# A change to a kernel

A Trainium2 kernel in raw Bass. Each change is traced through the code before it is run; then its result is given, and at the end why.

## The inputs

From the reference program:

~~~python
D_MODEL = 2048
BATCH = 1
SEQ = 256
DEPTH = 1
ATTN_WIDTH = D_MODEL // 2
ATTN_HEAD_DIM = 128
N_ATTN_HEADS = ATTN_WIDTH // ATTN_HEAD_DIM
SSM_WIDTH = D_MODEL - ATTN_WIDTH
SSM_HEAD_DIM = 64
N_SSM_HEADS = SSM_WIDTH // SSM_HEAD_DIM
N_SSM_GROUPS = 2
SSM_HEADS_PER_GROUP = N_SSM_HEADS // N_SSM_GROUPS
D_STATE = 128
SSM_CONV = 4
SSM_CHUNK = 256
SSM_CONV_CH = SSM_WIDTH + 2 * N_SSM_GROUPS * D_STATE
MOBA_BLOCK = 256
MOBA_TOPK = 3
MOBA_Q_CHUNK = 32
REL_BUCKETS = 32
REL_MAX_DIST = 128
FFN_DIM = 5632
FFN_CONV = 3
IN_COLS = 3 * ATTN_WIDTH + 2 * SSM_WIDTH + 2 * N_SSM_GROUPS * D_STATE + N_SSM_HEADS
EPS = 1e-6
GRID_W = 64
MEM_LEN = 256
NA_HEADS = 8
NA_HEAD_DIM = 128
NA_WIDTH = NA_HEADS * NA_HEAD_DIM
NA_ROWS_MAX = 8
NA_COLS = 16
MLA_HEADS = 8
MLA_Q_RANK = 512
MLA_KV_RANK = 256
MLA_NOPE_DIM = 128
MLA_ROPE_DIM = 64
MLA_V_DIM = 128
MLA_QK_DIM = MLA_NOPE_DIM + MLA_ROPE_DIM
MLA_WIDTH = MLA_HEADS * MLA_V_DIM
ROPE_THETA = 10000.0
Q_BLOCK = 128
X_HEADS = 4
def setup_inputs(seed=0):
    out = dict(first_inputs(seed))
    for name, value in second_inputs(seed + 1).items():
        if name != "x":
            out[name + "_2"] = value
    return out
def setup_inputs(seed=0):
    import zlib
    import numpy as np
    out = dict(_drawn_inputs(seed))
    spreads = {}
    factors = {'norm_mix_g': 2.761,
     'conv_ssm_b': 8.0,
     'd_skip': 4.111,
     'ssm_norm_g': 3.47,
     'norm_ffn_g': 3.278,
     'conv_ffn_b': 8.0,
     'ln_mix_2': 2.926,
     'q_norm_2': 8.0,
     'kv_norm_2': 4.916,
     'na_out_norm_2': 5.122,
     'mla_out_norm_2': 5.479,
     'ln_mem_2': 8.0,
     'mem_norm_2': 8.0,
     'ln_ffn_2': 5.037,
     'final_norm_2': 2.789}
    for name, (base, spread) in spreads.items():
        noise = np.random.default_rng([zlib.crc32(name.encode()), seed]).standard_normal(out[name].shape)
        drawn = base * np.exp(spread * noise) if base else spread * noise
        out[name] = __import__('jax').numpy.asarray(drawn.astype(out[name].dtype))
    for name, factor in factors.items():
        out[name] = (out[name] * factor).astype(out[name].dtype)
    return out
~~~

## The kernel

This version passes the check below. Parts that the changes do not touch are left out, as marked.

~~~python
from contextlib import ExitStack
import numpy as np
import concourse.bass as bass
from concourse import mybir
F32 = mybir.dt.float32
F32R = mybir.dt.float32r
I32 = mybir.dt.int32
ALU = mybir.AluOpType
ACT = mybir.ActivationFunctionType
AX_X = mybir.AxisListType.X
P = 128
D = 2048
S = 256
FF = 5632
FC = FF // P
EPS = 1e-6
MASKED = -3.0e38
TILE = 2048
HALF = TILE // 2
RAW = 4
SLOTS = 4
# ... lines 22 to 27 left out
STREAM = [("xk", 16), ("xv", 16), ("xs", 8), ("dt", 1), ("bz", 12), ("qkv", 24), ("wb", 8), ("wa", 8), ("up", 88), ("down", 44),
# ... lines 29 to 35 left out
H0 = {k: 2 * v for k, v in T0.items()}
GROUPS = [("msum", 1), ("xk", 4), ("xv", 4), ("xs", 2), ("dt", 1), ("bz", 3), ("qkv", 6), ("wb", 4), ("wa", 4), ("up", 22), ("down", 2),
          ("win2", 8), ("uq", 3), ("rot", 1), ("ukv", 4), ("wa2", 4),
          ("wb2", 4), ("xq", 4), ("xo", 4), ("gu", 22), ("down2", 2)]
G0, _g = {}, 0
for _name, _n in GROUPS:
    G0[_name] = _g
# ... lines 43 to 87 left out
    return TMP0[name]
K0 = {"mem": 0, "mix": 4, "ffn": 8, "lnmix": 12, "qkv": 20}
NORM = {_n: _i + 1 for _i, _n in enumerate(["mem", "mix", "mixs", "moba", "ffn", "lnmix", "qkv", "na", "mla"])}
def win2_group(g):
# ... lines 92 to 97 stand in the diff
BESIDE2 = {**{_i: [H0["win2"] + 56 + _i] for _i in range(8)},
           8: [H0["uq"], H0["uq"] + 1], 9: [H0["uq"] + 2, H0["uq"] + 3], 10: [H0["uq"] + 4, H0["uq"] + 5],
           11: ["rot", H0["ukv"]], **{_i: [H0["ukv"] + _i - 11] for _i in range(12, 18)},
           18: [H0["wa2"] + 3], 19: [H0["wa2"] + 4], 20: [H0["wa2"] + 5, H0["wa2"] + 6],
# ... lines 102 to 115 left out
def block_program(nc, stream, ada, xT, memT, vecs, consts, onehot, relb, rpb_dram, fin_row, out, rel_small,
                  rel_dram, k_dram, v_dram):
    ctx = ExitStack()
    with ctx:
        def sb(name, shape, dt=F32):
            return ctx.enter_context(nc.sbuf_tensor(name, shape, dt))
        def sem(name):
            return ctx.enter_context(nc.semaphore(name))
        raw = sb("raw", [P, RAW, TILE])
        w_hi = sb("w_hi", [P, SLOTS, HALF], F32R)
        w_lo = sb("w_lo", [P, SLOTS, HALF], F32R)
        res = sb("res", [P, 16, S])
        a_both = sb("a_both", [P, 16, 2, S], F32R)
        a_hi, a_lo = a_both[:, :, 0, :], a_both[:, :, 1, :]
        arena = sb("arena", [P, 15 * 1024])
        with nc.sbuf_tensor("work", [P, 4096], F32) as work, nc.sbuf_tensor("rstd", [P, 3 * S], F32) as rstd:
# ... lines 132 to 136 left out
        ones_r, after_r = sb("ones_r", [P, P], F32R), sb("after_r", [P, P], F32R)
        vec = sb("vec", [P, NVEC])
        con = sb("con", [P, NCONST])
        ones = sb("ones", [P, P])
        mod = sb("mod", [P, 6, 16])
        small = sb("small", [P, 64])
# ... lines 143 to 161 left out
        bias = work[:, 0:1024].rearrange("p (r n) -> p r n", r=2)
# ... lines 163 to 168 left out
        ps = ctx.enter_context(nc.psum_tensor("ps", [P, 8, 512], F32))
# ... lines 170 to 181 left out
        fin_ln = small[:, 48:64]
        fin_sq, fin_v, fin_u, fin_y = small[:, 48:56], small[:, 56:58], small[:, 58:60], small[:, 60:62]
        def mem_scaled(k):
            return ps[:, 4 + (k + 2) % 4, :].rearrange("p (c t) -> p c t", t=S)
        def res_tok(q):
            return res[:, 4 * q:4 * q + 4, :].rearrange("p (t c) n -> p t (c n)", t=2)
        def tok(i, t):
            return small[:, 40 + 4 * i + t:41 + 4 * i + t]
        tok_v, tok_u = small[:, 16:18], small[:, 18:20]
        TOKENS = {"na": small[:, 20:22], "mla": small[:, 22:24], "lnmem": small[:, 24:26], "lnffn": small[:, 40:42]}
# ... lines 192 to 203 left out
        def sq2(k, n=4):
            return sq[:, k % 2, 0:n * S].rearrange("p (c t) -> p c t", t=S)
# ... lines 206 to 231 left out
        ones_ready = sem("ones_ready")
        ada_used, ada_summed, mod_ready = sem("ada_used"), sem("ada_summed"), sem("mod_ready")
        dve_step, quarter_ready = sem("dve_step"), sem("quarter_ready")
# ... lines 235 to 256 left out
        out_ready, out_scaled, out_own, s_out = sem("out_ready"), sem("out_scaled"), sem("out_own"), sem("s_out")
        s_gain, rt_ready, rt_copied = sem("s_gain"), sem("rt_ready"), sem("rt_copied")
        tok_done, last_y, fsq_ready, fin_ready = sem("tok_done"), sem("last_y"), sem("fsq_ready"), sem("fin_ready")
        sq2_ready, sq2_done = sem("sq2_ready"), sem("sq2_done")
# ... lines 261 to 266 stand in the diff
        taps_ready = sem("taps_ready")
        fg_ready, hsq_ready = sem("fg_ready"), sem("hsq_ready")
        staged_turned = sem("staged_turned")
        ckv_high, ckv_low = sem("ckv_high"), sem("ckv_low")
# ... lines 271 to 273 left out
        def const(name, a=0, b=None):
            width = dict(CONST)[name]
            return con[:, C0[name] + a:C0[name] + (width if b is None else b)]
        def acc(G):
# ... lines 278 to 283 stand in the diff
            return ps[:, 4 * (g % 2) + 2:4 * (g % 2) + 4, :].rearrange("p b (c t) -> p (b c) t", t=S)
        def acc_tok(G):
            return ps[:, 2 * (G % 2):2 * (G % 2) + 2, :]
        def acc_b(c):
# ... lines 288 to 291 left out
        def head_out(u, chunks):
            if chunks == 1:
                return ps[:, 6 + u % 2:7 + u % 2, 0:S]
            return acc(u)[:, 0:chunks, :]
# ... lines 296 to 305 left out
        def _(sp):
# ... lines 307 to 338 left out
            for t in range(4, T0["up"]):
# ... lines 340 to 344 left out
                if 14 <= t < 18:
                    q = t - 14
                    sp.dma_start(res[:, 4 * q:4 * q + 4, :], xT[:, 4 * q:4 * q + 4, :]).then_inc(s_res[q], 16)
# ... lines 348 to 391 left out
        def _(pool):
            pool.memset(ones[:, :], 1.0).then_inc(ones_ready, 1)
# ... lines 394 to 403 left out
        def _(act):
            def hi(h, base):
# ... lines 406 to 412 left out
                if h is not None or base >= SLOTS:
                    act.wait_ge(half_used, n - SLOTS + 1)
# ... lines 415 to 425 left out
            def square2(k, src, n=4):
                if k >= 2:
                    act.wait_ge(sq2_done, k - 1)
                act.activation(sq2(k, n), src, ACT.Square).then_inc(sq2_ready, 1)
            def res_quad(q):
                return res[:, 4 * q:4 * q + 4, :]
            def operand(name, q, at, free):
# ... lines 433 to 435 left out
                act.copy(a_hi[:, at:at + 4, :], tmp_of(k)).then_inc(ah_ready, 1)
# ... lines 437 to 444 left out
            def exp_head(u):
                act.wait_ge(max_ready, u + 1)
                src = logit[:, u % 2, :] if u < 16 else ps[:, 4 + u % 2, :]
                for qt in range(2):
                    ins = act.activation(prob[:, u % 2, keys(u, qt)], src[:, keys(u, qt)],
                                         ACT.Exp, bias=small[:, 4 * (u % 2) + qt:4 * (u % 2) + qt + 1],
                                         scale=1.0 if u < 16 else 192 ** -0.5,
# ... lines 452 to 461 left out
            def head_operand(u, queries, at, gain, free):
                act.wait_ge(o_ready, u + 1)
                o = ps[:, 6 + u % 2, 0:S]
                act.activation(queries, o, ACT.Square).then_inc(hsq_ready, 1)
                act.wait_ge(half_used, free)
                act.activation(a_hi[:, at, :], o, ACT.Copy, scale=gain).then_inc(ah_ready, 1)
# ... lines 468 to 471 left out
            act.activation(small[:, 16:32], col("c", 0, 16), ACT.Silu).then_inc(c_ready, 1)
# ... lines 473 to 496 left out
            def mix_operand(q):
# ... lines 498 to 500 left out
                for j in range(4):
                    c = 4 * q + j
                    ins = act.activation(t[:, j, :], t[:, j, :], ACT.Identity, bias=mod[:, 1, c:c + 1],
                                         scale=mod[:, 0, c:c + 1])
# ... lines 505 to 554 left out
            def first_taps(name, g, j, par):
                act.wait_ge(half_used, H0[name] + 8 * g + 8)
                for c in range(4):
                    act.activation(conv[:, par, c, :], acc(G0[name] + g)[:, c, :], ACT.Identity,
                                   scale=col("cs_w", 4 * (4 * j + c) + 3), bias=col("cs_b", 4 * j + c))\
# ... lines 560 to 582 left out
            act.activation(dts[:, 3, 0:16], col("alog", 0, 16), ACT.Exp).then_inc(dt_exp, 1)
            his(hb + 16, 3)
            for j in range(2):
# ... lines 586 to 589 left out
                act.activation(z_r[:, 4 * j:4 * j + 4, :], acc(G), ACT.Silu).then_inc(evac[G % 2], 1)
# ... lines 591 to 594 left out
            def qkv_out(g):
# ... lines 596 to 602 left out
                if g < 4:
                    act.copy(region(0, 16)[:, 4 * g:4 * g + 4, :], acc(G)).then_inc(evac[G % 2], 1)
# ... lines 605 to 607 left out
            def mixs_high(q):
                act.wait_ge(y_scaled, q + 1)
                act.wait_ge(half_used, hq + 46 + 2 * q)
                act.copy(a_hi[:, 8 + 4 * q:12 + 4 * q, :], z_r[:, 4 * q:4 * q + 4, :]).then_inc(ah_ready, 1)
# ... lines 612 to 626 left out
            def segment_in(h):
# ... lines 628 to 630 left out
                for r, row in ((seg_hi, 4), (seg_lo, 5)):
                    act.activation(r[:, h % 2, 0:S], tri, ACT.Copy, scale=dts[:, row, h:h + 1])
                    ins = act.activation(r[:, h % 2, S:S + P], tri[:, 0:P], ACT.Copy, scale=dts[:, row, 16 + h:17 + h])
                ins.then_inc(seg_ready, 1)
            act.preload_act_table_set("natural_log_exp_and_others")
            act.copy(ones_r[:, :], ones[:, :])
# ... lines 637 to 646 left out
            for h in range(STATE_HEADS):
                act.wait_ge(seg_summed, h + 1)
                e = ps[:, 6 + h % 2, 0:384]
                act.activation(e, e, ACT.Exp).then_inc(decay_ready, 1)
# ... lines 651 to 657 left out
            for q in range(2):
                act.wait_ge(y_done, 4 * q + 4)
                act.activation(xs_r[:, 4 * q:4 * q + 4, :], z_r[:, 4 * q:4 * q + 4, :], ACT.Square).then_inc(zsq_ready, 1)
# ... lines 661 to 663 left out
            act.activation(rows2, ps[:, 6, :], ACT.Ln, scale=1.0 / 512, bias=small[:, 36:37]).then_inc(log_ready, 1)
            act.wait_ge(log_ready, 1)
            act.activation(rows2, rows2, ACT.Exp, scale=-0.5).then_inc(root_ready, 1)
# ... lines 667 to 679 left out
            beside(moba_until(15), H0["wa"])
# ... lines 681 to 688 left out
            ha, hu = H0["wa"], H0["up"]
            his(ha + 3, 1)
            for q in range(3):
                his(ha + 4 + 4 * q, 4)
                residual_ready("wa")(q)
                square2(K0["ffn"] + q, res_quad(q))
# ... lines 695 to 703 stand in the diff
            act.activation(row_b, ps[:, 4, 0:S], ACT.Ln, scale=1.0 / D, bias=small[:, 36:37]).then_inc(log_ready, 1)
            act.wait_ge(log_ready, 2)
            act.activation(row_a, row_b, ACT.Exp, scale=-0.5).then_inc(root_ready, 1)
            for c in range(16):
# ... lines 708 to 710 left out
                act.activation(a_hi[:, c, :], ffn_pair(c // 2)[:, c % 2, :], ACT.Identity, bias=mod[:, 4, c:c + 1])\
# ... lines 712 to 716 left out
            def hidden_high(name, n):
# ... lines 718 to 722 left out
                act.copy(a_hi[:, a:a + 4, :], hidden[:, 4 * quad:4 * quad + 4, :]).then_inc(hs_ready, 1)
# ... lines 724 to 749 left out
            def with_gain(name, q, gain):
# ... lines 751 to 753 left out
                gained(tmp_of(k), res[:, 4 * q:4 * q + 4, :], gain).then_inc(tmp_ready, 1)
# ... lines 755 to 758 left out
            def fin_squares(q):
                square2(K0["lnmix"] + 2 * q, res_quad(q))
                act.wait_ge(sq2_ready, K0["lnmix"] + 2 * q + 1)
                gained(res_quad(q), res_quad(q), lambda j: col("fin_g", 4 * q + j)).then_inc(fg_ready, 1)
                act.wait_ge(fg_ready, q + 1)
                square2(K0["lnmix"] + 2 * q + 1, res_quad(q))
# ... lines 765 to 785 left out
            act.wait_ge(sq2_ready, K0["qkv"] + 1)
            gained(ckv_r[:, 0:4, :], ckv_r[:, 0:4, :], lambda j: col("q_g", j)).then_inc(tmp_ready, 1)
            his(hw2 + 18, 3)
            def res_turned(q):
# ... lines 790 to 792 left out
                for t in range(2):
                    ins = act.activation(res_tok(q)[:, t, :], ps[:, 4 + 2 * t, :], ACT.Copy, scale=small[:, 42 + t:43 + t])
# ... lines 795 to 808 left out
            act.wait_ge(sq2_ready, K0["qkv"] + 2)
# ... lines 810 to 833 left out
            def side(i):
                if i == 4:
                    act.wait_ge(tmp_ready, t_qkv + 1)
                    act.wait_ge(half_used, hw2 + 60)
                    act.copy(a_hi[:, 8:12, :], ckv_r[:, 0:4, :]).then_inc(ckv_high, 1)
                if i == 7:
                    act.wait_ge(tmp_ready, t_qkv + 2)
                    act.wait_ge(half_used, hw2 + 63)
                    act.copy(a_hi[:, 12:14, :], ckv_r[:, 4:6, :]).then_inc(ckv_high, 1)
                if i in (14, 15):
# ... lines 844 to 848 left out
                    for t in range(2):
                        ins = act.activation(v2_r[:, t, 512 * j:512 * j + 512], acc_tok(G)[:, t, :], ACT.Copy,
                                             scale=tok(1, t))
# ... lines 852 to 888 left out
            def turned_high(name, q, free):
                act.wait_ge(quad_turned, (4 if name == "lnffn" else 0) + q + 1)
                act.wait_ge(half_used, free)
                gained(a_hi[:, 4 * q:4 * q + 4, :], quad_turned_at(q), lambda j: col(name + "_g", 4 * q + j)).then_inc(ah_ready, 1)
# ... lines 893 to 912 left out
            def exp_x(u):
                act.wait_ge(max_ready, u + 1)
                for qt in range(2):
                    ins = act.activation(prob[:, u % 2, qt * S:(qt + 1) * S], ps[:, 4, qt * S:(qt + 1) * S],
                                         ACT.Exp, bias=small[:, 4 * (u % 2) + qt:4 * (u % 2) + qt + 1],
                                         scale=512 ** -0.5,
                                         accum_out=small[:, 8 + 4 * (u % 2) + qt:9 + 4 * (u % 2) + qt])
# ... lines 920 to 927 left out
            def xo_high(q, src):
                act.wait_ge(half_used, hx + 26 + 2 * q)
                act.copy(a_hi[:, 4 * q:4 * q + 4, :], src).then_inc(ah_ready, 1)
# ... lines 931 to 972 left out
            def gate_silu(g, i=None):
                halves = hg + 8 * g + 8
                act.wait_ge(half_used, halves if i is None else i * 16 + halves)
                for t in range(2):
                    ins = act.activation(conv[:, g % 2, t, :], acc_tok(G0["gu"] + g)[:, t, 0:S], ACT.Silu,
                                         scale=tok(0, t))
# ... lines 979 to 1001 left out
            def fin2_square(q, t):
                at = 2048 + q % 2 * 1024 + 512 * t
                act.activation(work[:, at:at + 512], res_tok(q)[:, t, :], ACT.Square,
                               accum_out=fin_sq[:, 4 * t + q:4 * t + q + 1]).then_inc(fsq_ready, 1)
            def fin2_last(t):
                for q in range(2, 4):
                    act.wait_ge(last_y, 2 * t + q - 1)
# ... lines 1009 to 1014 stand in the diff
                    act.activation(y, y, ACT.Copy, scale=fin_y[:, t:t + 1]).then_inc(out_scaled if q == 0 else out_own, 1)
                act.wait_ge(out_own, t + 1)
                act.dma_start(out[t * P:(t + 1) * P, 512:1024], res_tok(1)[:, t, :]).then_inc(s_out, 16)
            def fin2_between(n):
                if n in (14, 17):
                    q = (n - 14) // 3
# ... lines 1021 to 1026 stand in the diff
                fin2_scaled(t)
        @block.tensor
        def _(pe):
            def wait_half(h, i=None, step=0):
                pe.wait_ge(lo_ready, h + 1 if i is None else i * step + (h + 1))
            def wait_high(h, i=None, step=0):
                pe.wait_ge(hi_ready, h + 1 if i is None else i * step + (h + 1))
            def half_T(h, out4, c0, first, last, chunks=4, i=None, step=0):
# ... lines 1035 to 1037 left out
                for k in range(2):
                    for f in range(chunks):
                        o, w = out4[:, f, :], cols(k, f)
                        pe.matmul(o, w_hi[:, h % SLOTS, w], a_hi[:, c0 + k, :], start=first and k == 0 and f % 2 == 0,
                                  stop=False, skip_group_check=True)
                        pe.matmul(o, w_hi[:, h % SLOTS, w], a_lo[:, c0 + k, :], start=False, stop=False,
                                  skip_group_check=True)
                wait_half(h, i, step)
                for k in range(2):
                    for f in range(chunks):
                        mm = pe.matmul(out4[:, f, :], w_lo[:, h % SLOTS, cols(k, f)], a_hi[:, c0 + k, :], start=False,
                                       stop=last and k == 1, skip_group_check=True)
                mm.then_inc(half_used, 1)
            def half_chunks(h, out2, c0, first, last, chunks_ready):
                wait_high(h)
                for k in range(2):
                    w = slice(k * 512, k * 512 + 512)
                    pe.wait_ge(fh_ready, chunks_ready + k)
                    for t in range(2):
                        pe.matmul(out2[:, t, :], a_hi[:, c0 + k, t * P:(t + 1) * P], w_hi[:, h % SLOTS, w],
                                  start=first and k == 0, stop=False, skip_group_check=True)
                    pe.wait_ge(fl_ready, chunks_ready + k)
                    for t in range(2):
                        pe.matmul(out2[:, t, :], a_lo[:, c0 + k, t * P:(t + 1) * P], w_hi[:, h % SLOTS, w],
                                  start=False, stop=False, skip_group_check=True)
                wait_half(h)
                for k in range(2):
                    w = slice(k * 512, k * 512 + 512)
                    for t in range(2):
                        mm = pe.matmul(out2[:, t, :], a_hi[:, c0 + k, t * P:(t + 1) * P], w_lo[:, h % SLOTS, w],
                                       start=False, stop=last and k == 1, skip_group_check=True)
                mm.then_inc(half_used, 1)
            def half_two(h, g, c0, first, last, i=None, step=0):
# ... lines 1071 to 1073 left out
                for k in range(2):
                    for f in range(4):
                        pe.matmul(acc_two(g)[:, f], w_hi[:, h % SLOTS, cols(k, f)], a_both[:, c0 + k],
                                  start=first and k == 0, stop=False, skip_group_check=True)
                wait_half(h, i, step)
                for k in range(2):
                    for f in range(4):
                        mm = pe.matmul(acc_two(g)[:, f, 0, :], w_lo[:, h % SLOTS, cols(k, f)],
                                       a_hi[:, c0 + k, :], start=False, stop=last and k == 1, skip_group_check=True)
                mm.then_inc(half_used, 1)
            def half_N(h, out2, c0, first, last, i=None, step=0):
                wait_high(h, i, step)
                for k in range(2):
                    for t in range(2):
                        w, a = slice(k * 512, k * 512 + 512), slice(t * P, (t + 1) * P)
                        pe.matmul(out2[:, t, :], a_hi[:, c0 + k, a], w_hi[:, h % SLOTS, w],
                                  start=first and k == 0, stop=False, skip_group_check=True)
                        pe.matmul(out2[:, t, :], a_lo[:, c0 + k, a], w_hi[:, h % SLOTS, w],
                                  start=False, stop=False, skip_group_check=True)
                wait_half(h, i, step)
                for k in range(2):
                    for t in range(2):
                        w, a = slice(k * 512, k * 512 + 512), slice(t * P, (t + 1) * P)
                        mm = pe.matmul(out2[:, t, :], a_hi[:, c0 + k, a], w_lo[:, h % SLOTS, w],
                                       start=False, stop=last and k == 1, skip_group_check=True)
                mm.then_inc(half_used, 1)
            def group_up(g, i=None):
                G, h0 = G0["up"] + g, H0["up"] + 8 * g
# ... lines 1102 to 1107 left out
            def group(kind, G, h0, al=None, i=None, chunks=4):
                n = G // 2
                pe.wait_ge(evac[G % 2], n if i is None else i + n) if (i is not None or n) else None
                for s in range(8):
                    if al is not None and s % 2 == 0:
                        al_quad(al + s // 2 + 1)
                    if kind == "T":
                        half_T(h0 + s, acc(G), 2 * s, s == 0, s == 7, chunks, i, 16)
# ... lines 1116 to 1130 left out
            def half_of(kind, name, n, per=8, c0=0, al=None):
# ... lines 1132 to 1137 left out
                if kind == "T":
                    half_T(h, acc(G), c0 + 2 * s, s == 0, s == per - 1)
                else:
                    half_N(h, acc_tok(G), c0 + 2 * s, s == 0, s == per - 1)
            def ada_sum(s, bank=7, at=0):
# ... lines 1143 to 1146 left out
                for r in range(4):
                    mm = pe.matmul(ps[32 * r:32 * r + 32, bank, at:at + 16], const("fold"), blocks[:, r, :],
                                   start=True, stop=True, skip_group_check=True)
                mm.then_inc(ada_summed, 1)
            def row_sums(name, *sums_):
                pe.wait_ge(r_ready, NORM[name])
                for o, parts in sums_:
                    for k, r in enumerate(parts):
                        mm = pe.matmul(o, ones[:, :], r, start=k == 0, stop=k == len(parts) - 1,
                                       skip_group_check=True)
                mm.then_inc(r_summed, 1)
            def token_sums(name, o, part_):
                pe.wait_ge(r_ready, NORM[name])
                for t in range(2):
                    mm = pe.matmul(o[:, t:t + 1], part_[:, t * P:(t + 1) * P], ones[:, 0:1], start=True, stop=True,
                                   skip_group_check=True)
                mm.then_inc(r_summed, 1)
            def transposed(src, o):
                for t in range(2):
# ... lines 1166 to 1171 stand in the diff
                    pe.wait_ge(rel_landed, 32)
                    pe.matmul(ps[0:8, 1, 0:S], tab_rel, tab_hot[:, 0:S],
                              start=True, stop=True).then_inc(rel_ps, 1)
                if n == 8:
                    pe.wait_ge(ones_ready, 1)
# ... lines 1177 to 1179 left out
                if n == 40:
                    pe.wait_ge(s_const, 16)
                    pe.wait_ge(row_ready, 1)
# ... lines 1183 to 1201 left out
            for k in range(16):
                w = slice(k * 16, (k + 1) * 16)
                pe.matmul(o, w_hi[:, h % 4, w], a_hi[:, k, :], start=k == 0, stop=False, skip_group_check=True)
                pe.matmul(o, w_hi[:, h % 4, w], a_lo[:, k, :], start=False, stop=False, skip_group_check=True)
                mm = pe.matmul(o, w_lo[:, h % SLOTS, w], a_hi[:, k, :], start=False, stop=k == 15,
                               skip_group_check=True)
# ... lines 1208 to 1241 left out
            for g in range(2):
                pe.matmul(ps[:, 4 + g, 0:S], bc_r[:, g, 0:P], bc_r[:, 2 + g, :], start=True, stop=True,
                          skip_group_check=True)
                pe.matmul(ps[:, 4 + g, S:S + P], bc_r[:, g, P:S], bc_r[:, 2 + g, P:S], start=True,
                          stop=True, skip_group_check=True).then_inc(gram_ready, 1)
            def segment(h):
# ... lines 1248 to 1253 left out
                for k, r in enumerate((seg_hi, seg_lo)):
                    pe.matmul(o[:, 0:S + P], after_r[:, :], r[:, h % 2, :], start=k == 0, stop=False, skip_group_check=True)
                for k, r in enumerate((seg_hi, seg_lo)):
                    mm = pe.matmul(o[:, P:S], ones_r[:, :], r[:, h % 2, S:S + P], start=False, stop=k == 1,
                                   skip_group_check=True)
# ... lines 1259 to 1285 left out
            def scores(u):
# ... lines 1287 to 1295 left out
                for qt in range(2):
                    o = ps[:, 4 + u % 2, keys(u, qt)]
                    a = slice(qt * P, (qt + 1) * P)
                    if u < 16:
                        mm = pe.matmul(o, q_r[:, h, a], k_r[:, h, 0:seen(u, qt)], start=True, stop=True,
                                       skip_group_check=True)
                    else:
                        pe.matmul(o, qn_r[:, h, a], kn_r[:, h, :], start=True, stop=False, skip_group_check=True)
                        mm = pe.matmul(o, ckv_r[:, h // 2, a], ckv_r[:, 6 + h % 2, :], start=False, stop=True,
                                       skip_group_check=True)
# ... lines 1306 to 1326 left out
            def values(u):
# ... lines 1328 to 1333 left out
                for kt in range(2):
                    n = P if u < 8 and kt else S
                    mm = pe.matmul(o[:, S - n:S], v[:, kt, h * P:(h + 1) * P], probT[:, u % 2, kt * S:kt * S + n],
                                   start=kt == 0, stop=kt == 1, skip_group_check=True)
# ... lines 1338 to 1357 left out
            beside(moba_until(15) + 3, H0["wa"])
            for n in range(12):
                if n < 4:
                    al_quad(moba_at(2 * n + 1) + 1)
                half_of("T", "wa", n, 4, 0)
            G = G0["wa"] + 3
            pe.wait_ge(evac[G % 2], G // 2)
            for p in range(2):
                for s in range(4):
# ... lines 1367 to 1377 stand in the diff
                            mm = pe.matmul(o, w_lo[:, h % SLOTS, w], a_hi[:, c, :], start=False, stop=c == 7,
                                           skip_group_check=True)
                    if p == 1:
# ... lines 1381 to 1384 left out
            pe.wait_ge(row_ready, 2)
            pe.wait_ge(r_ready, NORM["ffn"])
            for k in range(3):
                pe.matmul(ps[:, 4, 0:S], ones[:, :], early(k), start=k == 0, stop=False, skip_group_check=True)
            for p in range(2):
                if p:
# ... lines 1391 to 1400 stand in the diff
            with pe.Fori(0, 9) as i:
                for g in range(2, 4):
                    group_up(g, i)
            group_up(20)
            for s in range(8):
                if s == 0:
                    G = G0["up"] + 21
                    pe.wait_ge(evac[G % 2], G // 2)
                if s == 6:
                    G = G0["up"] + 20
                    pe.wait_ge(evac[G % 2], G // 2 + 1)
                    ada_sum(5, 0)
                half_N(H0["up"] + 168 + s, acc_up(21), 2 * s, s == 0, s == 7)
            def down(name, hs0):
# ... lines 1415 to 1437 left out
                def last_step(n):
                    pe.wait_ge(hl_ready, hs0 + n + 1)
                    for t in range(2):
                        a = slice(t * P, (t + 1) * P)
                        for s in range(4):
# ... lines 1443 to 1446 left out
                            for k in range(2):
                                w = slice(k * 512, k * 512 + 512)
                                pe.matmul(o, a_hi[:, c0 + k, a], w_hi[:, h % SLOTS, w], start=False, stop=False,
                                          skip_group_check=True)
                                pe.matmul(o, a_lo[:, c0 + k, a], w_hi[:, h % SLOTS, w], start=False, stop=False,
                                          skip_group_check=True)
                                mm = pe.matmul(o, a_hi[:, c0 + k, a], w_lo[:, h % SLOTS, w], start=False,
                                               stop=s % 2 == 1 and k == 1, skip_group_check=True)
# ... lines 1455 to 1499 left out
            def rotate(G, chunks):
                pe.wait_ge(evac[G % 2], G // 2)
                for j, c in enumerate(chunks):
                    mm = pe.matmul(acc(G)[:, j, :], const("rot"), ckv_r[:, c, :], start=True, stop=True,
                                   skip_group_check=True)
# ... lines 1505 to 1512 left out
            pe.wait_ge(row_ready, 3)
# ... lines 1514 to 1529 left out
            pe.matmul(ps[:, 5, 0:S], const("rot"), ckv_r[:, 6, :], start=True, stop=True,
                      skip_group_check=True).then_inc(rot_ready, 1)
# ... lines 1532 to 1537 left out
            pe.wait_ge(row_ready, 4)
# ... lines 1539 to 1582 left out
            for u in range(8, 24):
# ... lines 1584 to 1589 left out
                if u == 18:
                    pe.wait_ge(row_ready, 5)
# ... lines 1592 to 1663 left out
        def _(dve):
            linked = [0]
            def link(ins):
                linked[0] += 1
                ins.then_inc(dve_step, 1)
            def settle(extra=None):
                dve.wait_ge(dve_step, linked[0] if extra is None else extra + linked[0])
# ... lines 1671 to 1774 left out
            def add_up(k, dst, n=4):
                dve.wait_ge(sq2_ready, k + 1)
                dve.tensor_reduce(dst, sq2(k, n).rearrange("p c t -> p t c"), AX_X, ALU.add).then_inc(sq2_done, 1)
            def joined(k, first, dst):
                dve.wait_ge(sq2_done, k + 1)
                dve.tensor_reduce(dst, first.rearrange("p (c t) -> p t c", t=S), AX_X, ALU.add).then_inc(r_ready, 1)
# ... lines 1781 to 1789 left out
            def res_quad(q):
                return res[:, 4 * q:4 * q + 4, :]
# ... lines 1792 to 1834 left out
            def out_rows(dst, G, row, halves, n=4):
                dve.wait_ge(half_used, halves)
                dve.tensor_tensor(dst, acc(G)[:, 0:n, :], over_chunks(row, n), ALU.mult).then_inc(evac[G % 2], 1)
# ... lines 1838 to 1881 left out
            def heads_sum(n, src, dst):
                dve.wait_ge(hsq_ready, n)
                dve.tensor_reduce(dst, src.rearrange("p c t -> p t c"), AX_X, ALU.add).then_inc(r_ready, 1)
# ... lines 1885 to 1895 left out
            def hidden_low(hs0, n):
                dve.wait_ge(hs_ready, hs0 + n + 1)
                quad, a = n % 11, operand_at("down" if hs0 == 0 else "down2", n)
                dve.tensor_tensor(a_lo[:, a:a + 4, :], hidden[:, 4 * quad:4 * quad + 4, :],
                                  a_hi[:, a:a + 4, :].bitcast(F32), ALU.subtract).then_inc(hl_ready, 1)
# ... lines 1901 to 1959 left out
            dve.engine_nop().then_inc(row_ready, 1)
# ... lines 1961 to 2085 left out
            for q in range(2):
                dve.wait_ge(zsq_ready, q + 1)
                link(dve.tensor_reduce(early(q), xs_r[:, 4 * q:4 * q + 4, :].rearrange("p c t -> p t c"), AX_X,
# ... lines 2089 to 2093 left out
            link(dve.tensor_scalar(u, ps[:, 6, :], 1.0 / 512, EPS, ALU.mult, ALU.add))
# ... lines 2095 to 2112 left out
            def residual_part(name, q, gate):
                G = G0[name] + q
                residual(q, acc(G), H0[name] + 4 * q + 4, evac[G % 2], gate)
# ... lines 2116 to 2142 left out
            dve.engine_nop().then_inc(row_ready, 1)
            residual_part("wb", 3, 2)
            ada_rows(156)
            def wa_out(q, a, b):
                G = G0["wa"] + q
                if q == 3 and a == 0:
                    dve.wait_ge(wa_pair, 1)
# ... lines 2150 to 2160 stand in the diff
                wa_out(q, 0, 4).then_inc(evac[G % 2], 1)
                rows_to(ha + 4 * q + 4)
                if q:
                    add_up(K0["ffn"] + q - 1, early(q - 1))
# ... lines 2165 to 2172 stand in the diff
            dve.engine_nop().then_inc(evac[G % 2], 1)
            dve.wait_ge(r_summed, NORM["ffn"])
            dve.engine_nop().then_inc(sq2_done, 1)
            u = ps[:, 4, S:2 * S]
            dve.wait_ge(log_ready, 2)
            link(dve.tensor_scalar(u, ps[:, 4, 0:S], 1.0 / D, EPS, ALU.mult, ALU.add))
# ... lines 2179 to 2187 left out
            def ffn_scaled(c):
                if c >= 8:
                    dve.wait_ge(fl_ready, c - 7)
                dve.scalar_tensor_tensor(out=ffn_pair(c // 2)[:, c % 2, :], in0=res[:, c, :], scalar=mod[:, 3, c:c + 1],
                                         in1=row_p, op0=ALU.mult, op1=ALU.mult).then_inc(fs_ready, 1)
            def ffn_low(c):
                dve.wait_ge(fh_ready, c + 1)
                dve.scalar_tensor_tensor(out=a_lo[:, c, :], in0=ffn_pair(c // 2)[:, c % 2, :], scalar=mod[:, 4, c:c + 1],
                                         in1=a_hi[:, c, :].bitcast(F32), op0=ALU.add, op1=ALU.subtract)\
# ... lines 2197 to 2203 left out
            def turn_up(g, i=None):
                G, halves = G0["up"] + g, H0["up"] + 8 * g + 8
# ... lines 2206 to 2229 left out
            def last_slice_rows(i, first):
                for s in range(first, first + 2):
# ... lines 2232 to 2235 left out
                    dve.scalar_tensor_tensor(out=a, in0=ada_slot(160 + s % 2),
                                             scalar=small[:, bass.ds(i * 2 + (16 + s // 2), 1)], in1=a,
# ... lines 2238 to 2240 left out
            hu = H0["up"]
# ... lines 2242 to 2307 left out
            dve.tensor_tensor(row_a, row_b, row_c, ALU.mult).then_inc(row_ready, 1)
            dve.wait_ge(row_ready, 3)
# ... lines 2310 to 2350 left out
            dve.engine_nop().then_inc(row_ready, 1)
# ... lines 2352 to 2386 left out
            for u in range(8, 24):
# ... lines 2388 to 2404 left out
                if u == 17:
                    dve.wait_ge(r_summed, NORM["na"])
                    dve.tensor_scalar(tok_v, ps[:, 6, S:S + 2], 1.0 / 1024, EPS, ALU.mult, ALU.add).then_inc(row_ready, 1)
                    dve.wait_ge(row_ready, 5)
# ... lines 2409 to 2413 left out
            link(dve.tensor_scalar(v, v, 1.0 / 1024, EPS, ALU.mult, ALU.add))
# ... lines 2415 to 2427 left out
            for x in range(4):
# ... lines 2429 to 2435 left out
                neg = small[:, 4 * (u % 2):4 * (u % 2) + 2]
                link(dve.tensor_reduce(neg, ps[:, 4, :].rearrange("p (q k) -> p q k", q=2), AX_X, ALU.max,
# ... lines 2438 to 2492 left out
            def last_out(q, t):
                dve.wait_ge(tok_done, 2 * t + q - 1)
                token_residual(q, t, acc_tok(G0["down2"] + q)).then_inc(last_y, 1)
# ... lines 2496 to 2518 stand in the diff
                                         op0=ALU.mult, op1=ALU.mult).then_inc(out_ready, 1)
            def with_gain_row(n):
                if n in (15, 18):
# ... lines 2522 to 2530 left out
            dve.wait_ge(fin_ready, 1)
# ... lines 2532 to 2536 left out
            dve.wait_ge(fin_ready, 2)
# ... lines 2538 to 2549 left out
    both = np.stack([gate.reshape(k, -1, 256), value.reshape(k, -1, 256)], axis=2)
# ... lines 2551 to 2556 left out
    after = (p[:, None] > p[None, :]).astype(np.float32)
# ... lines 2558 to 2584 left out
def _layout(a):
# ... lines 2586 to 2596 left out
    up = a["w_up"][0]
    stream = np.concatenate([
        _tiles(a["w_xk_2"][0]), _tiles(a["w_xv_2"][0]), _tiles(w_in[:, 3072:4096]), dt[None],
        _tiles(np.concatenate([w_in[:, 5120:5632], w_in[:, 4096:5120]], axis=1)), _tiles(w_in[:, 0:3072]),
        _tiles(a["w_out"][0][1024:]), _tiles(a["w_out"][0][:1024]), _tiles(_pairs(up[:, :FF], up[:, FF:])), _down_tiles(a["w_down"][0])[DOWN_ORDER],
# ... lines 2602 to 2644 left out
~~~

## The check

Each version is built for the chip and then run in the instruction-level simulator with its race detector on. The run must end, and the outputs must be finite and agree with the reference within bounds. A version can fail by a data race, a semaphore race, a deadlock, NaN or inf, wrong values, a read of memory that it has not written, or a refusal by the build. The simulator fills memory that was never written with NaN and refuses most reads of bytes that still belong to an earlier tile.

## Change 1, to the kernel above

~~~diff
--- before.py
+++ after.py
@@ -92,6 +92,7 @@
     return G0["win2"] + g
 LAST_V = [0, 8, 4, 12]
 WIN2_TILES = list(range(28)) + [28 + (_c - 8) % 16 // 4 for _c in LAST_V]
+LAST_WA = [(0, 3), (3, 4)]
 XO_HALVES = [(0, 0), (0, 1), (0, 2), (0, 3), (1, 0), (1, 1), (1, 2), (1, 3), (0, 4), (0, 5), (1, 4), (1, 5), (0, 6), (0, 7),
              (1, 6), (1, 7)] + [(_g, _s) for _g in (2, 3) for _s in range(8)]
 XO_TILES = [4 * _g + _s // 2 for _g, _s in XO_HALVES[::2]]
@@ -261,6 +262,7 @@
         r_ready, r_summed, row_ready = sem("r_ready"), sem("r_summed"), sem("row_ready")
         tok_ps, tok_ready = sem("tok_ps"), sem("tok_ready")
         last_res, last_sq = sem("last_res"), sem("last_sq")
+        fin_summed, fin_log, fin_guess = sem("fin_summed"), sem("fin_log"), sem("fin_guess")
         wa_pair, log_ready, root_ready = sem("wa_pair"), sem("log_ready"), sem("root_ready")
         fs_ready, fh_ready, fl_ready = sem("fs_ready"), sem("fh_ready"), sem("fl_ready")
         xr_ready, mod_scaled = sem("xr_ready"), sem("mod_scaled")
@@ -278,6 +280,8 @@
             return ps[:, 2 * (G % 2):2 * (G % 2) + 2, :].rearrange("p b (c t) -> p (b c) t", t=S)
         def acc_two(g):
             return ps[:, 4 * (g % 2):4 * (g % 2) + 4, :].rearrange("p c (a t) -> p c a t", t=S)
+        def last_wa(f):
+            return ps[:, 5, 0:S] if f == 3 else acc(G0["wa"] + 3)[:, f, :]
         def acc_up(g):
             return ps[:, 4 * (g % 2):4 * (g % 2) + 2, :]
         def up_turned(g):
@@ -695,9 +699,9 @@
             k = K0["ffn"] + 3
             act.wait_ge(sq2_done, k - 1)
             for p in range(2):
+                a, b = LAST_WA[p]
                 act.wait_ge(last_res, p + 1)
-                act.activation(sq2(k)[:, 2 * p:2 * p + 2, :], res_quad(3)[:, 2 * p:2 * p + 2, :], ACT.Square)\
-                   .then_inc(sq2_ready if p else last_sq, 1)
+                act.activation(sq2(k)[:, a:b, :], res_quad(3)[:, a:b, :], ACT.Square).then_inc(sq2_ready if p else last_sq, 1)
                 if p == 0:
                     his(ha + 16, 4)
             act.wait_ge(r_summed, NORM["ffn"])
@@ -1009,6 +1013,11 @@
                     act.wait_ge(fsq_ready, 2 * t + q - 1)
                     fin2_square(q, t)
             def fin2_scaled(t):
+                act.wait_ge(fin_summed, t + 1)
+                y = fin_y[:, t:t + 1]
+                act.activation(y, fin_v[:, t:t + 1], ACT.Ln, scale=1.0 / D, bias=small[:, 36:37]).then_inc(fin_log, 1)
+                act.wait_ge(fin_log, t + 1)
+                act.activation(y, y, ACT.Exp, scale=-0.5).then_inc(fin_guess, 1)
                 act.wait_ge(fin_ready, t + 1)
                 for q in range(2):
                     y = res_tok(q)[:, t, :]
@@ -1021,6 +1030,8 @@
                     residual_ready("down2")(q)
                     for t in range(2):
                         fin2_square(q, t)
+                if n == 19:
+                    act.preload_act_table_set("natural_log_exp_and_others")
             down("down2", fin2_between)
             for t in range(2):
                 fin2_last(t)
@@ -1166,6 +1177,9 @@
                     mm = pe.transpose(o[:, t * P:(t + 1) * P], src[:, t * P:(t + 1) * P], ident)
                 mm.then_inc(tok_ps, 1)
             ident = const("ident")
+            pe.wait_ge(ones_ready, 1)
+            for _ in range(30):
+                pe.matmul(ps[:, 0, 0:P], ones[:, :], ones[:, :], start=True, stop=True, skip_group_check=True)
             early4 = [early(k) for k in range(4)]
             for n in range(64):
                 if n == 2:
@@ -1367,11 +1381,13 @@
                     h = H0["wa"] + 12 + s
                     if p == 0:
                         wait_half(h)
+                    elif s == 0:
+                        pe.wait_ge(row_ready, 2)
                     for k in range(2):
-                        for f in range(2 * p, 2 * p + 2):
+                        for f in range(*LAST_WA[p]):
                             w = slice(k * 512 + f * P, k * 512 + (f + 1) * P)
-                            o, c = acc(G)[:, f, :], 2 * s + k
-                            pe.matmul(o, w_hi[:, h % SLOTS, w], a_hi[:, c, :], start=c == 0 and f % 2 == 0, stop=False,
+                            o, c = last_wa(f), 2 * s + k
+                            pe.matmul(o, w_hi[:, h % SLOTS, w], a_hi[:, c, :], start=c == 0 and f != 1, stop=False,
                                       skip_group_check=True)
                             pe.matmul(o, w_hi[:, h % SLOTS, w], a_lo[:, c, :], start=False, stop=False,
                                       skip_group_check=True)
@@ -1391,10 +1407,14 @@
                     pe.wait_ge(sq2_ready, K0["ffn"] + 4)
                 else:
                     pe.wait_ge(last_sq, 1)
-                for j in range(2 * p, 2 * p + 2):
+                for j in range(*LAST_WA[p]):
                     mm = pe.matmul(ps[:, 4, 0:S], ones[:, :], sq2(K0["ffn"] + 3)[:, j, :], start=False, stop=j == 3,
                                    skip_group_check=True)
             mm.then_inc(r_summed, 1)
+            h = H0["up"]
+            wait_high(h)
+            for _ in range(14):
+                pe.matmul(ps[:, 6, :], ones_r[:, :], w_hi[:, h % SLOTS, 0:512], start=True, stop=True, skip_group_check=True)
             for n in range(8):
                 half_chunks(H0["up"] + n, acc_up(0), 2 * n, n == 0, n == 7, 2 * n + 1)
             group_up(1)
@@ -2150,11 +2170,13 @@
                 else:
                     dve.wait_ge(half_used, ha + 4 * q + 4)
                 for j in range(a, b):
-                    o = acc(G)[:, j, :]
+                    o = last_wa(j) if q == 3 else acc(G)[:, j, :]
                     ins = dve.scalar_tensor_tensor(out=o, in0=o, scalar=mod[:, 2, 4 * q + j:4 * q + j + 1],
                                                    in1=row_b, op0=ALU.mult, op1=ALU.mult)
                 link(ins)
                 settle()
+                if a == 3:
+                    return dve.tensor_tensor(res[:, 15, :], last_wa(3), res[:, 15, :], ALU.add)
                 return dve.tensor_tensor(res_quad(q)[:, a:b, :], acc(G)[:, a:b, :], res_quad(q)[:, a:b, :], ALU.add)
             for q in range(3):
                 G = G0["wa"] + q
@@ -2165,8 +2187,8 @@
             add_up(K0["ffn"] + 2, early(2))
             parts_ready(10)
             G = G0["wa"] + 3
-            wa_out(3, 0, 2).then_inc(last_res, 1)
-            ins = wa_out(3, 2, 4)
+            wa_out(3, *LAST_WA[0]).then_inc(last_res, 1)
+            ins = wa_out(3, *LAST_WA[1])
             ins.then_inc(last_res, 1)
             ada_mod(4)
             dve.wait_ge(last_res, 2)
@@ -2496,23 +2518,16 @@
             def token_root(t):
                 v, u, y = fin_v[:, t:t + 1], fin_u[:, t:t + 1], fin_y[:, t:t + 1]
                 dve.wait_ge(fsq_ready, 6 + 2 * t)
-                link(dve.tensor_reduce(v, fin_sq[:, 4 * t:4 * t + 4], AX_X, ALU.add))
+                dve.tensor_reduce(v, fin_sq[:, 4 * t:4 * t + 4], AX_X, ALU.add).then_inc(fin_summed, 1)
+                dve.wait_ge(fin_summed, t + 1)
+                link(dve.tensor_scalar(u, v, 1.0 / D, EPS, ALU.mult, ALU.add))
                 settle()
-                link(dve.tensor_scalar(v, v, 2.0 ** 26 / D, EPS * 2.0 ** 26, ALU.mult, ALU.add))
+                dve.wait_ge(fin_guess, t + 1)
+                link(dve.tensor_scalar(u, u, y, y, ALU.mult, ALU.mult))
                 settle()
-                link(dve.tensor_scalar(u.bitcast(I32), v.bitcast(I32), 1, None, ALU.logical_shift_right))
+                link(dve.tensor_scalar(u, u, -0.5, 1.5, ALU.mult, ALU.add))
                 settle()
-                link(dve.tensor_scalar(y.bitcast(I32), u.bitcast(I32), -1.0, float(0x5F3759DF - 2 ** 31), ALU.mult,
-                                       ALU.add))
-                settle()
-                for three in (3.0, 12.0, 768.0):
-                    link(dve.tensor_scalar(u, v, y, y, ALU.mult, ALU.mult))
-                    settle()
-                    ins = dve.tensor_scalar(y, u, -three, y, ALU.add, ALU.mult)
-                    if three < 768.0:
-                        link(ins)
-                        settle()
-                ins.then_inc(fin_ready, 1)
+                dve.tensor_scalar(y, u, y, None, ALU.mult).then_inc(fin_ready, 1)
             def token_scaled(q, t):
                 y = res_tok(q)[:, t, :]
                 dve.scalar_tensor_tensor(out=y, in0=y, scalar=fin_y[:, t:t + 1], in1=gain_row[:, q, :],
~~~

### Trace

1. Hunks in order.
- `LAST_WA = [(0, 3), (3, 4)]`: the split of the last `wa` group goes from 2+2 chunks to 3+1.
- Three new semaphores: `fin_summed`, `fin_log`, `fin_guess`.
- `last_wa(f)`: chunk 3 moves to `ps[:, 5, 0:S]`; chunks 0 to 2 stay in `acc`.
- ScalarE squares use the new split.
- `fin2_scaled` gains Ln and Exp on `fin_y`; a table preload comes at n == 19.
- TensorE: 30 matmuls into bank 0 at the start.
- The last `wa` group: new split, new start flag, a `row_ready` wait.
- The ffn row sums use the new split; 14 matmuls go into bank 6.
- VectorE: `wa_out` uses `last_wa`, with a special return for a == 3.
- `token_root` becomes one Newton step from the ScalarE value.

2. Group number. The `GROUPS` counts before `wa` are 1+4+4+2+1+3+6+4 = 25, so the last `wa` group is G = 28, parity 0, banks 0 and 1. Chunks 0 and 1 are the halves of bank 0, chunk 2 is the first half of bank 1, and chunk 3 is now in bank 5.

3. Start flags: `start=c == 0 and f != 1`. In pass 0, f = 0 starts bank 0, f = 1 finds its bits cleared and overwrites, and f = 2 starts bank 1. In pass 1, f = 3 starts bank 5. The Trainium skill's PSUM page says a starting matmul clears the bits of its whole bank in the written quadrants; no two starts share a bank here. For c = 1 to 7 all three products accumulate, and `stop` at c == 7 is harmless. The values are right.

4. Does pass 1 collide with VectorE? `wa_out(3, 0, 3)` works on banks 0 and 1 after `wa_pair`, while TensorE writes bank 5. `wa_out(3, 3, 4)` waits `half_used` ≥ ha + 16, which pass 1 produces, and only then touches bank 5. TensorE meanwhile goes on to bank 4 for the row sums. The banks are disjoint.

5. Who used bank 5 before? `scores(15)` wrote `ps[:, 4 + u % 2]` = bank 5. For u < 16 the exponential reads `logit`, so the PSUM scores are read on the way to `logit`; `max_ready`, the exponential and `values(15)` follow, and TensorE has run `values(15)` itself by `beside(moba_until(15) + 3, ...)`. The new `pe.wait_ge(row_ready, 2)` also places pass 1 after the VectorE row work. Its increment, `dve.engine_nop().then_inc(row_ready, 1)`, stands before `residual_part("wb", 3, 2)`, hence before every `wa_out`. It does not wait on pass 1, so no cycle forms.

6. ScalarE between the passes: after `last_sq`, `his(ha + 16, 4)` waits for `half_used` of halves ha + 12 to ha + 15, which pass 1 raises. Pass 1 needs only `row_ready` 2 and the operands of pass 0. The chain ends.

7. Bank 5 afterwards. `group_up(1)` writes `acc_up(1)`, banks 4 and 5. Before that TensorE waits `sq2_ready` ≥ K0["ffn"] + 4, raised by the second square, which waits `last_res` 2, raised by the VectorE add that reads bank 5. Closed.

8. Residual slices. For a = 0, `res_quad(3)[:, 0:3]` is chunks 12 to 14 with `acc(G)[:, 0:3]`; for a = 3, `res[:, 15, :]` with `last_wa(3)`, and the scalar is `mod[:, 2, 15:16]`. Each VectorE op has one PSUM tensor input, `row_b` being in SBUF if it is one of the `rstd` rows (its definition is left out). `link` and `settle` order the in-place product before the add. Squares cover 0:3 then 3:4, and the row sums j = 0, 1, 2 then 3, stopping at 3. All sixteen chunks are summed once.

9. Opening matmuls. `pe.wait_ge(ones_ready, 1)` follows the Pool memset of all of `ones`, so both operands are written. Output is 128 columns of bank 0. The next shown TensorE work is bank 1 at n == 2. Any later TensorE use of bank 0 is in order on that engine, and its readers wait on later matmuls. Nothing shown has another engine in bank 0 that early.

10. The 14 matmuls into `ps[:, 6, :]`. Operands: `ones_r` was already read by `segment`, and `w_hi` slot H0["up"] % 4 is guarded by `wait_high(h)`; both are F32R. 512 columns fill exactly one bank. Slot reuse is safe: the `half_used` for this half is raised by the following `half_chunks`.

11. Is bank 6 idle then? Its last shown users are the even attention heads, `ps[:, 6 + u % 2, 0:S]`. ScalarE and VectorE take the operands from it, and TensorE has waited `al_quad` for those before the `wa` matmuls. The modulation sums default to bank 7. The ffn row is in bank 4. The result of `group_up(1)` is turned into banks 6 and 7 later by VectorE, in `turn_up(1)`, which first waits `half_used` for that group. One place stays open: `ffn_pair`, which VectorE and ScalarE use during these matmuls, with four pairs in rotation (`c >= 8` waits `fl_ready` c - 7). A pair is 2 × 256 fp32, one bank in size, and its definition is left out. It cannot sit in banks 0 and 1, which `half_chunks` writes meanwhile; whether it is SBUF or another bank is not shown. No printed line puts it in bank 6.

12. Final statistic, t = 0. `fsq_ready` reaches 4 from q = 0, 1 and 6 after `fin2_last(0)`. VectorE reduces into `fin_v[:, 0]`, raising `fin_summed` to 1. ScalarE, in `fin2_scaled(0)` after `fin2_last(0)`, writes `fin_y` = Ln(v/D + eps), waits `fin_log` 1, then Exp with -0.5 gives the inverse root and `fin_guess` 1. VectorE forms u = v/D + eps, then u·y·y, then 1.5 - 0.5u, then y·u. That is one correct Newton step. For t = 1 the counts are 8, 2, 2, 2.

13. Could the two engines block there? ScalarE waits `fin_summed` t + 1, whose only need is squares it issued earlier; VectorE waits `fin_guess` t + 1, after raising `fin_summed`. For t = 0 ScalarE needs `last_y` 1 and 2, both of which VectorE raises before that root. No cycle, even if VectorE runs the t = 1 residuals first.

14. Races in the same stretch: both engines only read v after `fin_summed`. y is overwritten by VectorE after `fin_guess`, and ScalarE reads it again only after `fin_ready`. Each u step is followed by `settle`. `fin_u`, `fin_v` and `fin_y` occupy columns 56 to 61 of `small`, distinct per t. Bias `small[:, 36:37]` lies outside the printed late ranges (40 to 45, 48 to 63, 0 to 26), and the same bias serves the earlier Ln calls. Two [P, 1] fp32 scalars share a dtype, as the skill's VectorE page demands.

15. The preload at n == 19 changes only the active table. The following functions are Square, Copy, Ln and Exp; the named set holds Exp and Ln, and the ScalarE page calls copy a filler in every set. Placement cannot change data if loads are inserted before functions that need them.

16. Weighing: flags, counts and waits close. The riskiest access is the bank 6 burst beside `ffn_pair`, for which no shown line gives a conflict; the new bank 5 chunk is closed by `row_ready` 2 and the `last_res` chain. The forecast is that the version passes, with a bank conflict in bank 6 as the leading alternative.

Verdict before the run: it passes the check (chance of passing: 72 in 100).

### Result

The version passed the check. It also gave the right result on a Trainium2 chip.

## Why change 1 passed

A near version failed with a data race:

~~~text
PsumBankConflict: PSUM bank conflict (core 0): DVE READ(ps) and the earlier PE WRITE(ps) both use PSUM bank 1, partitions 0-31, and nothing orders them: the earlier instruction is PE instruction #4114 and engine DVE is only synchronized with PE instructions through #4095.
Prior Instruction I-8757 :  PE Matmult out=[dt.float32@ps_set+768:[[4096, 128], [1, 256]]] in=[dt.float32r@a_both_set+3072:[[8192, 128], [1, 256]], dt.float32r@w_hi_set+1408:[[4096, 128], [1, 128]]] start_tensor_calc=False stop_tensor_calc=False tile_size=(128, 128) tile_position=(0, 0) 
[cut]
~~~

From that version to this one:

~~~diff
--- before.py
+++ after.py
@@ -281,4 +281,6 @@
         def acc_two(g):
             return ps[:, 4 * (g % 2):4 * (g % 2) + 4, :].rearrange("p c (a t) -> p c a t", t=S)
+        def last_wa(f):
+            return ps[:, 5, 0:S] if f == 3 else acc(G0["wa"] + 3)[:, f, :]
         def acc_up(g):
             return ps[:, 4 * (g % 2):4 * (g % 2) + 2, :]
@@ -1380,9 +1382,11 @@
                     if p == 0:
                         wait_half(h)
+                    elif s == 0:
+                        pe.wait_ge(row_ready, 2)
                     for k in range(2):
                         for f in range(*LAST_WA[p]):
                             w = slice(k * 512 + f * P, k * 512 + (f + 1) * P)
-                            o, c = acc(G)[:, f, :], 2 * s + k
-                            pe.matmul(o, w_hi[:, h % SLOTS, w], a_hi[:, c, :], start=c == 0 and f % 2 == 0, stop=False,
+                            o, c = last_wa(f), 2 * s + k
+                            pe.matmul(o, w_hi[:, h % SLOTS, w], a_hi[:, c, :], start=c == 0 and f != 1, stop=False,
                                       skip_group_check=True)
                             pe.matmul(o, w_hi[:, h % SLOTS, w], a_lo[:, c, :], start=False, stop=False,
@@ -2167,9 +2171,11 @@
                     dve.wait_ge(half_used, ha + 4 * q + 4)
                 for j in range(a, b):
-                    o = acc(G)[:, j, :]
+                    o = last_wa(j) if q == 3 else acc(G)[:, j, :]
                     ins = dve.scalar_tensor_tensor(out=o, in0=o, scalar=mod[:, 2, 4 * q + j:4 * q + j + 1],
                                                    in1=row_b, op0=ALU.mult, op1=ALU.mult)
                 link(ins)
                 settle()
+                if a == 3:
+                    return dve.tensor_tensor(res[:, 15, :], last_wa(3), res[:, 15, :], ALU.add)
                 return dve.tensor_tensor(res_quad(q)[:, a:b, :], acc(G)[:, a:b, :], res_quad(q)[:, a:b, :], ALU.add)
             for q in range(3):
~~~

The weak place is VectorE working on chunks 0 to 2 of the last `wa` group while TensorE still multiplies chunk 3. G is 28, so `acc(G)` is banks 0 and 1, and chunks 2 and 3 share bank 1.

The near version kept chunk 3 there through `acc(G)[:, f, :]`. Its message shows this: `ps_set+768` is 512 + 256, the second half of bank 1. Operands `a_both_set+3072` (3072 / 512, so c = 6) and `w_hi_set+1408` (slot 1, column 384, so f = 3) place PE #4114 in pass p = 1. VectorE was synchronized only through #4095, likely the `wa_pair` increment. The VectorE read is likely chunk 2 in `wa_out(3, 0, 3)`; the message does not name its line.

The rule is in the message and the skill's PSUM page: two engines may not use one bank and quadrant unordered, even on different columns.

`return ps[:, 5, 0:S] if f == 3 else ...` moves chunk 3 to bank 5, and `f != 1` gives that bank its own start. VectorE reads bank 5 only after `half_used` reaches ha + 16, which pass 1 raises. `pe.wait_ge(row_ready, 2)` places pass 1 after earlier VectorE row work; its removal was not run.

The trace in hindsight. The forecast was right. Step 4 decided it, separating banks 0 and 1 from bank 5, with steps 5 and 7 ordering bank 5 before and after. Step 5 names the wrong head: `for u in range(8, 24)`, with the wait on `NORM["na"]` at `u == 17`, puts head 15 in the neighbourhood attention after `wa`, so `scores(15)` and `values(15)` had not run. The heads before `wa` are u = 0 to 7, and the last of them, u = 7, also scores in bank 5. Step 5 also leaned on left-out lines for the earlier bank 5 readers, step 8 for `row_b`, step 11 for `ffn_pair` and the bank 6 readers, and step 15 on how table loads are placed. The simulator pass settles the open bank 6 doubt of step 11 for the checker; on the chip only a right result is known.

To carry over. When a group's output chunks lie in the same partition quadrants and are split so that one engine reads some while TensorE still writes others, map each chunk to its PSUM bank: the split must fall on a bank boundary or move the late chunk to a bank that is idle, as here with its own start flag.
